# A change to a kernel

A Trainium2 kernel in raw Bass for eight cores. Each change is traced through the code before it is run; then its result is given, and at the end why.

## The inputs

From the reference program:

~~~python
D_MODEL = 1024
BATCH = 1
SEQ = 512
DEPTH = 1
HEAD_DIM = 64
RET_HEADS = 8
SWA_Q_HEADS = 8
SWA_KV_HEADS = 2
SWA_GROUP = SWA_Q_HEADS // SWA_KV_HEADS
RET_WIDTH = RET_HEADS * HEAD_DIM
SWA_Q_WIDTH = SWA_Q_HEADS * HEAD_DIM
SWA_KV_WIDTH = SWA_KV_HEADS * HEAD_DIM
MIX_WIDTH = RET_WIDTH + SWA_Q_WIDTH
IN_SPLITS = (RET_WIDTH, RET_WIDTH, RET_WIDTH, RET_WIDTH, SWA_Q_WIDTH, SWA_KV_WIDTH, SWA_KV_WIDTH)
IN_WIDTH = sum(IN_SPLITS)
RET_CHUNK = 128
ROPE_BASE = 10000.0
WINDOW = 128
SWA_BLOCK = 128
PEER_HEADS = 8
PEER_KEYS = 128
PEER_EXPERTS = PEER_KEYS * PEER_KEYS
PEER_QDIM = 256
PEER_HALF = PEER_QDIM // 2
PEER_TOPK = 16
PEER_TOKEN_BLOCK = 128
PLE_DIM = 256
EPS = 1e-6
kernel_name = "hybrid_retention_swa_peer_block"
_drawn_inputs = setup_inputs
def setup_inputs(seed: int = 0) -> dict:
    key = jax.random.key(seed)
    ks = jax.random.split(key, 16)
    f32 = jnp.float32
    nrm = lambda k, shape, scale: jax.random.normal(k, shape, f32) * scale
    return {
        "x": nrm(ks[0], (BATCH, SEQ, D_MODEL), 1.0),
        "p": nrm(ks[1], (DEPTH, BATCH, SEQ, PLE_DIM), 1.0),
        "g_mix": 1.0 + nrm(ks[2], (DEPTH, D_MODEL), 0.02),
        "w_in": nrm(ks[3], (DEPTH, D_MODEL, IN_WIDTH), D_MODEL ** -0.5),
        "q_norm": 1.0 + nrm(ks[4], (DEPTH, HEAD_DIM), 0.02),
        "k_norm": 1.0 + nrm(ks[5], (DEPTH, HEAD_DIM), 0.02),
        "sinks": nrm(ks[6], (DEPTH, SWA_Q_HEADS), 0.5),
        "w_out": nrm(ks[7], (DEPTH, MIX_WIDTH, D_MODEL), MIX_WIDTH ** -0.5),
        "g_ffn": 1.0 + nrm(ks[8], (DEPTH, D_MODEL), 0.02),
        "peer_w_query": nrm(ks[9], (DEPTH, D_MODEL, PEER_HEADS * PEER_QDIM), D_MODEL ** -0.5),
        "peer_sub_keys": nrm(ks[10], (DEPTH, 2, PEER_KEYS, PEER_HALF), PEER_HALF ** -0.5),
        "peer_u": nrm(ks[11], (DEPTH, PEER_EXPERTS, D_MODEL), D_MODEL ** -0.5),
        "peer_v": nrm(ks[12], (DEPTH, PEER_EXPERTS, D_MODEL), 0.3),
        "g_ple": 1.0 + nrm(ks[13], (DEPTH, D_MODEL), 0.02),
        "w_ple_gate": nrm(ks[14], (DEPTH, D_MODEL, D_MODEL), D_MODEL ** -0.5),
        "w_ple_proj": nrm(ks[15], (DEPTH, PLE_DIM, D_MODEL), PLE_DIM ** -0.5),
    }
def setup_inputs(seed=0):
    import zlib
    import numpy as np
    out = dict(_drawn_inputs(seed))
    spreads = {}
    factors = {'q_norm': 8.0, 'k_norm': 7.856, 'sinks': 64.0, 'g_ffn': 3.023, 'g_ple': 49.04}
    for name, (base, spread) in spreads.items():
        noise = np.random.default_rng([zlib.crc32(name.encode()), seed]).standard_normal(out[name].shape)
        drawn = base * np.exp(spread * noise) if base else spread * noise
        out[name] = __import__('jax').numpy.asarray(drawn.astype(out[name].dtype))
    for name, factor in factors.items():
        out[name] = (out[name] * factor).astype(out[name].dtype)
    return out
~~~

## The kernel

This version passes the check below. Parts that the changes do not touch are left out, as marked.

~~~python
from contextlib import ExitStack
import concourse.bass as bass
from concourse import mybir
F32 = mybir.dt.float32
F32R = mybir.dt.float32r
U32 = mybir.dt.uint32
I32 = mybir.dt.int32
ALU = mybir.AluOpType
ACT = mybir.ActivationFunctionType
AX = mybir.AxisListType
CORES = 8
P = 128
D = 1024
SEQ = 512
OWN = SEQ // CORES
TB = SEQ // P
KC = D // P
HC = KC // 2
HD = 64
RH = 8
KVH = 2
HH = RH // 2
RW = RH * HD
BANK = 512
HB = BANK // 2
PH = 8
KEYS = 128
TOPK = 16
BATCHES = 2
BT = OWN // BATCHES
QUARTERS = P // BT
QW = D // QUARTERS
QH = PH // QUARTERS
ROUNDS = BATCHES * QH
STEPS = ROUNDS * TOPK
BATCH_STEPS = STEPS // BATCHES
PLE = 256
PC = PLE // P
EPS = 1e-6
NEG = -3.0e38
SCALE = float(HD) ** -0.5
UNIT = HC * BANK
U_K, U_S, U_SKV, U_Q, U_G, U_V, U_O, U_WQ = 0, 2, 4, 5, 7, 9, 11, 15
U_GATE = U_WQ + 2 * (2 * PH * KEYS // BANK)
U_PLE = U_GATE + 4
UNITS = U_PLE + 1
RAW = 9
SPLIT = (U_K, U_K + 1, U_SKV, U_V, U_V + 1)
PAIRS = 2
BY_CHUNK = (U_K, U_K + 1)
POOL_LO = (U_V + 1,)
W_PIECES = (slice(0, 2), slice(2, HC))
X_PIECES = W_PIECES + (slice(HC, KC),)
ROWS = 13
class Chain:
    def __init__(self, eng, sem):
        self.eng, self.sem, self.n = eng, sem, 0
    def step(self, ins):
        ins.then_inc(self.sem, 1)
        self.n += 1
    def settle(self):
        self.eng.wait_ge(self.sem, self.n)
class Shared:
    def __init__(self, sb, sem):
        self.ident, self.fold = sb("ident", [P, P]), sb("fold", [P, P])
        self.own, self.x1 = sb("own", [P, BATCHES, QW]), sb("x1", [P, BATCHES, QW])
        self.xT_own = self.own[:, :, :].rearrange("p b (c t) -> p (b c) t", t=OWN)
        self.ownT = sb("ownT", [P, KC, OWN])
        self.kq = sb("kq", [P, TB, RW])
        self.gcol = sb("gcol", [P, 3, KC])
        self.keys, self.pT = sb("keys", [P, 2, KEYS]), sb("pT", [P, PC, OWN])
        self.sq2, self.ms2, self.inv2, self.rstd2 = (sb(n, [P, BATCHES]) for n in ("sq2", "ms2", "inv2", "rstd2"))
        self.mT = sb("mT", [P, KC, OWN])
        self.output_full, self.x1_done, self.x1T_full, self.x1T_done = (
            sem(n) for n in ("output_full", "x1_done", "x1T_full", "x1T_done"))
        self.sq2_done, self.ms2_full, self.inv2_done = (sem(n) for n in ("sq2_done", "ms2_full", "inv2_done"))
class Weights:
    def __init__(self, nc, sb, sem, wts, shared):
        def at_next(name, shape, dt):
            base = (nc.sbuf_base + 31) // 32 * 32
            return sb(name, shape, dt), base
        def over(name, base):
            return nc.alloc_sbuf_tensor_at(f"over_{name}", [P, UNIT], F32, offset=base)[:, :]
        self.wts = wts
        self.hT, hT_base = at_next("hT", [P, 2 * KC * TB * P], F32R)
        raw = [sb(f"w_raw{i}", [P, UNIT])[:, :] for i in range(RAW)]
        self.hi, hi_base = zip(*[at_next(f"w_hi{i}", [P, UNIT], F32R) for i in range(PAIRS)])
        self.lo, lo_base = zip(*[at_next(f"w_lo{i}", [P, UNIT], F32R) for i in range(PAIRS)])
        self.landed = [sem(f"w_landed{u}") for u in range(UNITS)]
        self.first_landed = [sem(f"w_first_landed{i}") for i in range(len(W_PIECES))]
        self.chunk_hi, self.chunk_lo = sem("w_chunk_hi"), sem("w_chunk_lo")
        self.hi_done, self.dve_lo, self.pool_lo, self.used = (
            sem(n) for n in ("w_hi_done", "w_lo_by_vector", "w_lo_by_gpsimd", "w_used"))
        places = [raw[u % RAW] for u in range(2 * RAW + 2)]
        places += [over("hi1", hi_base[1]), over("lo1", lo_base[1]), over("hi0", hi_base[0])]
        places += [over(f"tokens{i}", hT_base + i * UNIT * 4) for i in range(4)]
        places += [shared.kq[:, :, :].rearrange("p b d -> p (b d)")]
        self.place = dict(enumerate(places))
        self.free = [self.place[u] for u in range(U_O, U_WQ)]
        self.free_late = [self.place[u] for u in range(U_WQ, 2 * RAW + 2)]
    def wait_lo(self, eng, u):
        s = SPLIT.index(u) + 1
        by_pool = sum(v in POOL_LO for v in SPLIT[:s])
        if u in POOL_LO:
            eng.wait_ge(self.pool_lo, by_pool)
        else:
            eng.wait_ge(self.dve_lo, s - by_pool - len(BY_CHUNK))
    def wait_hi(self, eng, u):
        eng.wait_ge(self.hi_done, SPLIT.index(u) + 1 - len(BY_CHUNK))
    def load_first(self, sp, i):
        at = slice(W_PIECES[i].start * BANK, W_PIECES[i].stop * BANK)
        sp.dma_start(self.place[U_K][:, at], self.wts[U_K][:, at]).then_inc(self.first_landed[i], 16)
    def load(self, sp, u):
        if RAW <= u < 2 * RAW + 2:
            if u - RAW in BY_CHUNK:
                sp.wait_ge(self.chunk_lo, HC * (u - RAW - U_K + 1))
            elif u - RAW in SPLIT:
                self.wait_lo(sp, u - RAW)
            else:
                sp.wait_ge(self.used, u - RAW + 1)
        elif u in (2 * RAW + 2, 2 * RAW + 3):
            sp.wait_ge(self.used, U_V + 1)
        elif 2 * RAW + 4 <= u < U_PLE:
            sp.wait_ge(self.used, U_V + 2)
        sp.dma_start(self.place[u], self.wts[u]).then_inc(self.landed[u], 16)
    def split_chunk_hi(self, act, k):
        u, c = U_K + k // HC, k % HC
        at = slice(c * BANK, (c + 1) * BANK)
        if u == U_K:
            act.wait_ge(self.first_landed[[c < piece.stop for piece in W_PIECES].index(True)], 16)
        else:
            act.wait_ge(self.landed[u], 16)
        act.activation(self.hi[u - U_K][:, at], self.place[u][:, at], ACT.Copy).then_inc(self.chunk_hi, 1)
    def split_chunk_lo(self, dve, k):
        u, c = U_K + k // HC, k % HC
        at = slice(c * BANK, (c + 1) * BANK)
        dve.wait_ge(self.chunk_hi, k + 1)
        dve.tensor_tensor(self.lo[u - U_K][:, at], self.place[u][:, at], self.hi[u - U_K][:, at].bitcast(F32), ALU.subtract)\
           .then_inc(self.chunk_lo, 1)
    def split_hi(self, act, u):
        s = SPLIT.index(u)
        act.wait_ge(self.landed[u], 16)
        if s >= PAIRS:
            act.wait_ge(self.used, SPLIT[s - PAIRS] + 1)
        act.activation(self.hi[s % PAIRS][:, :], self.place[u], ACT.Copy).then_inc(self.hi_done, 1)
    def split_lo(self, eng, u, by_pool=False):
        assert by_pool == (u in POOL_LO)
        self.wait_hi(eng, u)
        s = SPLIT.index(u) % PAIRS
        eng.tensor_tensor(self.lo[s][:, :], self.place[u], self.hi[s][:, :].bitcast(F32), ALU.subtract)\
           .then_inc(self.pool_lo if by_pool else self.dve_lo, 1)
    def part(self, u, c, width=BANK):
        at, s = slice(c * width, (c + 1) * width), SPLIT.index(u) % PAIRS
        return self.hi[s][:, at], self.lo[s][:, at]
def split_product(pe, out, pairs, start, stop, low_made):
    last, many = None, len(pairs)
    for n, ((ah, al), (bh, _)) in enumerate(pairs):
        pe.matmul(out, ah, bh, start=(start and n == 0), stop=False)
        pe.matmul(out, al, bh, start=False, stop=False)
    low_made()
    for n, ((ah, _), (_, bl)) in enumerate(pairs):
        last = pe.matmul(out, ah, bl, start=False, stop=(stop and n == many - 1))
    return last
def half(n):
    return slice(n * OWN, (n + 1) * OWN)
def own_product(pe, w, out, a, u0, done=None):
    for h in range(2):
        pe.wait_ge(w.landed[u0 + h], 16)
        for c in range(HC):
            for n in range(2):
                last = pe.matmul(out[half(n), 0:HB], a[:, h * HC + c, :],
                                 w.place[u0 + h][:, c * BANK + n * HB:c * BANK + (n + 1) * HB],
                                 start=(h + c == 0), stop=(h == 1 and c == HC - 1))
        if done is not None:
            last.then_inc(done, 1)
    return last
def turned(bank):
    return bank.rearrange("p (c n t) -> p n c t", n=2, t=OWN)
def quarter(n):
    return slice(n * BT, (n + 1) * BT)
def batch(n):
    return slice(n * BT, (n + 1) * BT)
def batch_product(pe, out, aT, unit, chunks, ends, cols=slice(0, QW)):
    for k in chunks:
        for q in range(QUARTERS):
            at = k % HC * BANK + q % 2 * QW
            last = pe.matmul(out[quarter(q), 0:cols.stop - cols.start], aT[:, k, :],
                             unit(q // 2, k // HC)[:, at + cols.start:at + cols.stop], start=(k == ends[0]), stop=(k == ends[1]))
    return last
def turn_batch(pe, out, src, ident):
    for c in range(2):
        last = pe.transpose(out[:, c * P:(c + 1) * P], src[:, c * P:(c + 1) * P], ident[:, :])
    return last
def keep_turned_batch(dve, to, bank, gain):
    return dve.tensor_tensor(to.rearrange("p (q c) t -> p c q t", c=2),
                             bank[:, 0:2 * P].rearrange("p (c q t) -> p c q t", c=2, q=QUARTERS),
                             gain.rearrange("p (q c) -> p c q", c=2).unsqueeze(3).broadcast_to([P, 2, QUARTERS, BT]), ALU.mult)
def output_bank(psum, b):
    return psum[1 - b]
def output_product(pe, psum, w, mT, chunks, b):
    for k in chunks:
        for n in range(2):
            pe.wait_ge(w.landed[U_O + n + (0 if k >= HC else 2)], 16)
        last = batch_product(pe, output_bank(psum, b), mT[:, :, batch(b)],
                             lambda panel, h: w.place[U_O + panel + 2 - 2 * h], (k,), (HC, HC - 1))
    return last
def add_own(pe, psum, shared, b):
    for c in range(2):
        for q in range(QUARTERS):
            pe.matmul(output_bank(psum, b)[quarter(q), c * P:(c + 1) * P], shared.xT_own[:, 2 * q + c, batch(b)],
                      shared.ident[:, :], start=False, stop=False)
def keep_x1(dve, psum, shared, b):
    dve.wait_ge(shared.output_full, b + 1)
    dve.tensor_copy(shared.x1[:, b, :], output_bank(psum, b)[:, 0:QW]).then_inc(shared.x1_done, 1)
def square_batch(act, shared, b, scratch):
    act.wait_ge(shared.x1_done, b + 1)
    act.activation(scratch, shared.x1[:, b, :], ACT.Square, scale=float(D) ** -0.5, accum_out=shared.sq2[:, b:b + 1])\
       .then_inc(shared.sq2_done, 1)
def mean_square_batch(pe, bank, shared, b):
    pe.wait_ge(shared.sq2_done, b + 1)
    pe.matmul(bank[:, b:b + 1], shared.fold[:, :], shared.sq2[:, b:b + 1], start=True, stop=True).then_inc(shared.ms2_full, 1)
def inverse_batch(dve, bank, shared, b, chain):
    dve.wait_ge(shared.ms2_full, b + 1)
    chain.step(dve.tensor_scalar(shared.ms2[:, b:b + 1], bank[:, b:b + 1], EPS, None, ALU.add))
    chain.settle()
    dve.reciprocal(shared.inv2[:, b:b + 1], shared.ms2[:, b:b + 1]).then_inc(shared.inv2_done, 1)
def root_batch(act, shared, b):
    act.wait_ge(shared.inv2_done, b + 1)
    return act.activation(shared.rstd2[:, b:b + 1], shared.inv2[:, b:b + 1], ACT.Sqrt)
def query_bank(psum, r):
    return psum[(6, 7, 6, 5)[r]]
def query_unit(w, g):
    return lambda panel, h: w.place[U_WQ + 2 * QH * g + 2 * panel + h]
def hybrid_layer(nc, xT_win, x_own, g_cols, wts, qk_gain, sinks, ident_c, fold_c, cos_c, sin_c, decay_c, wq_c, wk_c,
                 mask_c, keys_t, uv, p_t, out):
    with ExitStack() as ctx:
        def sb(name, shape, dt=F32):
            return ctx.enter_context(nc.sbuf_tensor(name, shape, dt))
        def sem(name):
            return ctx.enter_context(nc.semaphore(name))
        psum = [ctx.enter_context(nc.psum_tensor(f"bank{i}", [P, BANK], F32)) for i in range(8)]
        b = Shared(sb, sem)
        w = Weights(nc, sb, sem, wts, b)
        first = (b.gcol[:, :, :], g_cols)
        late = [(b.keys[:, :, :], keys_t), (b.pT[:, :, :], p_t)]
        mixer(nc, sem, psum, w, b, xT_win, first, qk_gain, sinks, cos_c, sin_c, wq_c, wk_c, mask_c, late)
        experts(nc, sem, psum, w, b, uv, out)
def mixer(nc, sem, psum, w, shared, xT_win, first, qk_gain, sinks, cos_c, sin_c, wq_c, wk_c, mask_c, late):
    ORDER = (3, 2, 1, 0)
    WAKE = 7
    NB = TB + 1
    HALF = HD // 2
    OLDEST = OWN
    with ExitStack() as ctx:
        def sb(name, shape, dt=F32):
            return ctx.enter_context(nc.sbuf_tensor(name, shape, dt))
        ident, fold, own, x1, ownT, kq, gcol = (
            shared.ident, shared.fold, shared.own, shared.x1, shared.ownT, shared.kq, shared.gcol)
        space = sb("space", [P, (TB + 3) * D])
        xT = space[:, 0:KC * SEQ].rearrange("p (c t) -> p c t", c=KC)
        sq_sum = space[:, KC * SEQ:(KC + 1) * SEQ]
        ones = sb("ones", [P, 1])
        taken = [0]
        def later(*shape):
            size = 1
            for n in shape:
                size *= n
            at = space[:, taken[0]:taken[0] + size]
            taken[0] += size
            assert taken[0] <= (TB + 3) * D
            return at.rearrange("p (a b) -> p a b", a=shape[0]) if len(shape) == 2 else \
                at.rearrange("p (a b c) -> p a b c", a=shape[0], b=shape[1])
        hT_hi, hT_lo = (w.hT[:, i * KC * TB * P:(i + 1) * KC * TB * P].rearrange("p (c t) -> p c t", c=KC) for i in range(2))
        ms, inv_ms, rstd = (sb(n, [P, NB]) for n in ("ms", "inv_ms", "rstd"))
        NG = HH + 2 * KVH
        sqk, sqk_sq = sb("sqk", [P, NG, HD]), sb("sqk_sq", [P, NG, HD])
        sv = sb("sv", [P, 2, KVH * HD])
        qk_stat = sb("qk_stat", [P, 4, NG])
        gqk = sb("gqk", [P, 3])
        mask, sink = sb("mask", [P, 2 * P - OLDEST]), sb("sink", [P, HH])
        masked = sb("masked", [P, HH, 2 * P])
        turned_kq = [[t.rearrange("p h (x d) -> p h x d", x=2) for t in pair] for pair in
                     ([masked[:, 2 * i:2 * i + 2, :].rearrange("p a (b d) -> p (a b) d", d=HD) for i in range(2)],
                      [t[:, 0:HH, :] for t in (sqk, sqk_sq)])]
        prob = masked
        probT = later(HH, 2, P)
        st = sb("window_stats", [P, 8, HH])
        top, m, negm, sink_gap, sink_e, row_sum, den, rden = (st[:, i, :] for i in range(8))
        mixS = sb("mixS", [P, HH, HD])
        rq = sb("rq", [P, HH * HD])
        v = later(TB, RW)
        sqT, skT = v[:, 0, 0:HH * OWN].rearrange("p (k t) -> p k t", k=HH), v[:, 0, HH * OWN:RW]
        kw = later(TB - 1, RW)
        cos, sin = sb("cos", [P, NB, HALF]), sb("sin", [P, NB, HALF])
        wq, wk, wq_inv = sb("wq", [P, HH, OWN]), sb("wk", [P, TB - 1, RH]), sb("wq_inv", [P, HH])
        grid, grid_f, fold_bits = sb("grid", [P, P], I32), sb("grid_f", [P, P]), sb("fold_bits", [P, P], U32)
        causal = sb("causal", [P, OWN])
        rkT, rqT, rqwT = later(HH, P), later(HH, OWN), later(HH, OWN)
        attn = later(RH, OWN)
        state = later(HH, P)
        ret = later(HH, HD)
        silu = sb("silu", [P, HH, HD])
        rs = sb("ret_stats", [P, 3, HH])
        head_stats, moments = sb("head_stats", [P, HH, 6]), sb("moments", [P, HH, 2])
        mT = shared.mT
        x_landed = [sem(f"x_landed{i}") for i in range(len(X_PIECES))]
        first_landed, const_landed, score_const_landed, late_landed = (
            sem(n) for n in ("first_landed", "const_landed", "score_const_landed", "late_landed"))
        zeros_set, tables_made, rk_weighted = (sem(n) for n in ("zeros_set", "tables_made", "rk_weighted"))
        pool_made = sem("pool_made")
        GRID, ONES, X_KEPT, STATE_ZEROS, OLDEST_ZEROS = range(1, 6)
        inv_done, qk_inv_done, qk_root_done, ret_inv_done, ret_root_done = (
            sem(n) for n in ("inv_done", "qk_inv_done", "qk_root_done", "ret_inv_done", "ret_root_done"))
        sq_done, sq_summed, ms_full, rstd_done, hT_hi_done, hT_lo_done, ownT_done = (
            sem(n) for n in ("sq_done", "sq_summed", "ms_full", "rstd_done", "hT_hi_done", "hT_lo_done", "ownT_done"))
        sqk_kept, qk_ready, qkT_full, qkT_kept = (
            sem(n) for n in ("sqk_kept", "qk_ready", "qkT_full", "qkT_kept"))
        gqk_done, score_full, masked_done, negm_done, exp_done, probT_full, probT_kept, av_full, rden_done, mixS_done = (
            sem(n) for n in ("gqk_done", "score_full", "masked_done", "negm_done", "exp_done", "probT_full",
                             "probT_kept", "av_full", "rden_done", "mixS_done"))
        k_full, kq_kept, rotated, kw_done, silu_done = (
            sem(n) for n in ("k_full", "kq_kept", "rotated", "kw_done", "silu_done"))
        rkT_full, rkT_kept, rqT_full, rqT_kept, rqw_done, rscore_full, attn_done = (
            sem(n) for n in ("rkT_full", "rkT_kept", "rqT_full", "rqT_kept", "rqw_done", "rscore_full", "attn_done"))
        v_full, v_kept, state_full, state_kept, ret_full, mixR_done = (
            sem(n) for n in ("v_full", "v_kept", "state_full", "state_kept", "ret_full", "mixR_done"))
        mixT_full, mT_done, steps = (sem(n) for n in ("mixT_full", "mT_done", "mixer_steps"))
        consts = [(cos[:, :, :], cos_c), (sin[:, :, :], sin_c), (gqk[:, 0:2], qk_gain), (wk[:, :, :], wk_c)]
        score_consts = [(mask[:, :], mask_c[:, OLDEST:2 * P]), (sink[:, :], sinks), (wq[:, :, :], wq_c)]
        ALL_CONSTS, ALL_SCORE_CONSTS, ALL_LATE = 16 * len(consts), 16 * len(score_consts), 16 * len(late)
        block = ctx.enter_context(nc.Block())
        def tokens(b):
            return slice(b * P, (b + 1) * P)
        def h_part(c, b):
            return hT_hi[:, c, tokens(b)], hT_lo[:, c, tokens(b)]
        def kv_bank(b):
            return psum[(1, 0, 3, 2)[b]]
        def score_bank(k):
            return psum[6 + k // 2]
        WINDOW_Q, WINDOW_KV, WINDOW_T, RET_Q, RET_G, MIX_T = (psum[i] for i in (6, 7, 4, 5, 2, 5))
        MS1, STATE, MS2 = (psum[i] for i in (4, 4, 5))
        X1T = psum[2]
        @block.sync
        def _(sp):
            def load_x(i):
                sp.dma_start(xT[:, X_PIECES[i], :], xT_win[:, X_PIECES[i], :]).then_inc(x_landed[i], 16)
            for i in range(len(W_PIECES)):
                load_x(i)
                w.load_first(sp, i)
            load_x(len(W_PIECES))
            for u in range(U_K + 1, U_SKV + 1):
                w.load(sp, u)
            for dst, src in consts:
                sp.dma_start(dst, src).then_inc(const_landed, 16)
            for u in range(U_SKV + 1, U_G):
                w.load(sp, u)
            for dst, src in score_consts:
                sp.dma_start(dst, src).then_inc(score_const_landed, 16)
            for u in range(U_G, U_O):
                w.load(sp, u)
            for dst, src in late:
                sp.dma_start(dst, src).then_inc(late_landed, 16)
            for u in range(U_O, U_WQ + 3):
                w.load(sp, u)
            sp.wait_ge(kw_done, TB - 1)
            sp.wait_ge(rkT_full, 1)
            w.load(sp, U_PLE)
            for u in range(U_WQ + 3, U_PLE):
                w.load(sp, u)
        @block.tensor
        def _(pe):
            def window_kv(b):
                w.wait_hi(pe, U_SKV)
                at = (3 - b) * 2 * P
                return split_product(pe, WINDOW_KV[:, at:at + 2 * P],
                                     [(h_part(c, b), w.part(U_SKV, c, 2 * P)) for c in range(KC)],
                                     True, True, lambda: w.wait_lo(pe, U_SKV))
            def wake():
                pe.wait_ge(zeros_set, 1)
                for n in range(WAKE):
                    pe.matmul(MS1[:, :], masked[:, 0, 0:P], masked[:, 0:2, :].rearrange("p a b -> p (a b)"), start=True,
                              stop=True)
            def key_chunks(ks, blocks):
                for k in ks:
                    at = slice(k % HC * BANK, (k % HC + 1) * BANK)
                    for x, high in ((hT_hi, w.hi), (hT_lo, w.hi), (hT_hi, w.lo)):
                        pe.wait_ge(hT_hi_done if x is hT_hi else hT_lo_done, k + 1)
                        pe.wait_ge(w.chunk_hi if high is w.hi else w.chunk_lo, k + 1)
                        for b in blocks:
                            last = pe.matmul(kv_bank(b)[:, :], x[:, k, tokens(b)], high[k // HC][:, at],
                                             start=(k == 0 and x is hT_hi and high is w.hi),
                                             stop=(k == KC - 1 and high is w.lo))
                return last
            def mean_squares():
                pe.wait_ge(pool_made, ONES)
                pe.wait_ge(sq_summed, 1)
                own = slice(SEQ - OWN, SEQ)
                for col, at, to in [(b, tokens(b), slice(0, P)) for b in range(TB)] + [(TB, own, half(n)) for n in range(2)]:
                    last = pe.matmul(MS1[to, col:col + 1], sq_sum[:, at], ones[:, :], start=True, stop=True)
                last.then_inc(ms_full, 1)
            def project(u, b, bank, h):
                w.wait_hi(pe, u)
                return split_product(pe, bank[:, :], [(h_part(h * HC + c, b), w.part(u, c)) for c in range(HC)],
                                     h == 0, h == 1, lambda: w.wait_lo(pe, u))
            def turn_window():
                pe.wait_ge(tables_made, 1)
                pe.wait_ge(qk_ready, 1)
                for n in range(NG // 2):
                    last = pe.transpose(WINDOW_T[:, n * P:(n + 1) * P], sqk[:, 2 * n:2 * n + 2, :]
                                        .rearrange("p h d -> p (h d)"), ident[:, :])
                last.then_inc(qkT_full, 1)
            def window_scores():
                pe.wait_ge(qkT_kept, 2)
                for k in range(HH):
                    for kv in range(KVH):
                        last = pe.matmul(score_bank(k)[half(kv), k % 2 * 2 * P + OLDEST:(k % 2 + 1) * 2 * P],
                                         sqT[half(kv), k, :], skT[half(kv), OLDEST:2 * P], start=True, stop=True)
                    if k % 2:
                        last.then_inc(score_full, 1)
# ... lines 420 to 428 left out
            def window_outputs():
                pe.wait_ge(probT_kept, 2)
                for k in range(HH):
                    for kb in range(2):
                        for kv in range(KVH):
                            last = pe.matmul(WINDOW_T[half(kv), k * HD:(k + 1) * HD], probT[:, k, kb, half(kv)],
                                             sv[:, kb, kv * HD:(kv + 1) * HD], start=(kb == 0), stop=(kb == 1))
                last.then_inc(av_full, 1)
            def turn_mixed(src):
                for c in range(2):
                    last = pe.transpose(MIX_T[:, c * P:(c + 1) * P], src[:, 2 * c:2 * c + 2, :]
                                        .rearrange("p h d -> p (h d)"), ident[:, :])
                last.then_inc(mixT_full, 1)
            def output(chunks, batches):
                for k in chunks:
                    for b in batches:
                        last = output_product(pe, psum, w, mT, (k,), b)
                return last
# ... lines 447 to 528 left out
            for n in range(2 * QH):
                pe.wait_ge(w.landed[U_WQ + n], 16)
            pe.wait_ge(shared.x1T_done, 1)
            batch_product(pe, query_bank(psum, 0), ownT[:, :, batch(0)], query_unit(w, 0), range(HC), (0, KC - 1))
# ... lines 533 to 537 left out
        def _(act):
            def hT_high(c):
                act.wait_ge(x_landed[[c < piece.stop for piece in X_PIECES].index(True)], 16)
                act.activation(hT_hi[:, c, :], xT[:, c, :], ACT.Copy, scale=gcol[:, 0, c:c + 1]).then_inc(hT_hi_done, 1)
            def keep(dst, bank, b, done):
                act.activation(dst, bank, ACT.Copy, scale=rstd[:, b:b + 1]).then_inc(done, 1)
            def keep_keys(n, b):
                if b:
                    act.wait_ge(k_full, n + 1)
                else:
                    act.wait_ge(w.used, U_K + 2)
                keep(kq[:, b, :], kv_bank(b)[:, :], b, kq_kept)
            def keep_values(b):
                if b < TB - 1:
                    act.wait_ge(v_full, b + 1)
                else:
                    act.wait_ge(w.used, U_V + 2)
                keep(v[:, b, :], kv_bank(b)[:, :], b, v_kept)
            def keep_mixed(n):
                act.wait_ge(mixT_full, n + 1)
                c0 = (1 - n) * HC
                act.activation(mT[:, c0:c0 + HC, :].rearrange("p (n c) t -> p n c t", n=2), turned(MIX_T[:, 0:2 * P]), ACT.Copy)\
                   .then_inc(mT_done, 1)
# ... lines 561 to 601 left out
            act.wait_ge(w.used, U_G + 2)
            act.activation(silu[:, :, :].rearrange("p h d -> p (h d)"), RET_G[:, 0:HB], ACT.Silu, scale=rstd[:, TB:NB])\
               .then_inc(silu_done, 1)
            act.preload_act_table(ACT.Exp)
# ... lines 606 to 637 left out
        def _(pool):
            def weigh_keys(b):
                pool.wait_ge(rotated, TB - b)
                pool.tensor_tensor(kw[:, b, :].rearrange("p (h d) -> p h d", d=HD),
                                   kq[:, b, :].rearrange("p (h d) -> p h d", d=HD),
                                   wk[:, b, :].unsqueeze(2).broadcast_to([P, RH, HD]), ALU.mult).then_inc(kw_done, 1)
            pool.iota(grid[:, :], pattern=[[1, P]], base=P, channel_multiplier=-1).then_inc(pool_made, 1)
            pool.memset(ones[:, :], 1.0).then_inc(pool_made, 1)
            for landed in x_landed:
                pool.wait_ge(landed, 16)
            pool.tensor_copy(shared.xT_own, xT[:, :, SEQ - OWN:SEQ]).then_inc(pool_made, 1)
            pool.wait_ge(ms_full, 1)
            pool.memset(state[:, :, :], 0.0).then_inc(pool_made, 1)
            pool.wait_ge(const_landed, ALL_CONSTS)
            for b in (2, 1, 0):
                weigh_keys(b)
            pool.wait_ge(rotated, TB)
            pool.memset(prob[:, :, 0:OLDEST], 0.0).then_inc(pool_made, 1)
            w.split_lo(pool, U_V + 1, True)
        @block.vector
        def _(dve):
            chain = Chain(dve, steps)
            def hT_low(c):
                dve.wait_ge(hT_hi_done, c + 1)
                dve.scalar_tensor_tensor(out=hT_lo[:, c, :], in0=xT[:, c, :], scalar=gcol[:, 0, c:c + 1],
                                         in1=hT_hi[:, c, :].bitcast(F32), op0=ALU.mult, op1=ALU.subtract)\
                   .then_inc(hT_lo_done, 1)
# ... lines 665 to 678 left out
            def make_tables():
                dve.wait_ge(pool_made, GRID)
                chain.step(dve.tensor_copy(grid_f[:, :], grid[:, :]))
                chain.step(dve.tensor_scalar(fold_bits[:, :], grid[:, :].bitcast(U32), BT - 1, None, ALU.bitwise_and))
                chain.settle()
                dve.tensor_scalar(ident[:, :], grid_f[:, :], float(P), None, ALU.is_equal).then_inc(tables_made, 1)
                chain.step(dve.tensor_scalar(causal[:, :], grid_f[:, 0:OWN], float(OWN), None, ALU.is_ge))
                chain.settle()
                chain.step(dve.tensor_copy(grid_f[:, :], fold_bits[:, :]))
                chain.settle()
                dve.tensor_scalar(fold[:, :], grid_f[:, :], 0.0, None, ALU.is_equal).then_inc(tables_made, 1)
            dve.memset(masked[:, 0:2, :], 0.0).then_inc(zeros_set, 1)
            make_tables()
# ... lines 692 to 774 left out
                chain.step(dve.bn_stats(head_stats[:, h, :], outputs[:, h, :]))
            chain.settle()
            for h in range(HH):
                chain.step(dve.bn_aggr(moments[:, h, :], head_stats[:, h, :]))
            chain.settle()
            chain.step(dve.tensor_scalar(var, moments[:, :, 1], EPS, None, ALU.add))
            chain.step(dve.tensor_tensor(ret[:, :, :], outputs, mean, ALU.subtract))
            dve.wait_ge(silu_done, 1)
            chain.settle()
            dve.reciprocal(inv, var).then_inc(ret_inv_done, 1)
            chain.step(dve.tensor_tensor(silu[:, :, :], silu[:, :, :], ret[:, :, :], ALU.mult))
            dve.wait_ge(ret_root_done, 1)
            chain.settle()
            dve.tensor_tensor(ret[:, :, :], silu[:, :, :], inv_dev.unsqueeze(2).broadcast_to([P, HH, HD]), ALU.mult)\
               .then_inc(mixR_done, 1)
            dve.wait_ge(late_landed, ALL_LATE)
            keep_x1(dve, psum, shared, 0)
            dve.wait_ge(shared.x1T_full, 1)
            keep_turned_batch(dve, ownT[:, :, batch(0)], X1T, gcol[:, 1, :]).then_inc(shared.x1T_done, 1)
            inverse_batch(dve, MS2, shared, 0, chain)
def experts(nc, sem, psum, w, shared, uv, out):
    BEGIN = (0, 0, 12, 26)
    COPY_AT = 20
    EMBED_AT = (BATCH_STEPS - 2, STEPS - 4)
    AWAKE = {STEPS - 8: 3, STEPS - 7: 3, STEPS - 6: 2, STEPS - 5: 2, STEPS - 4: 1, STEPS - 3: 2}
    LAST = 2
    HALF_PICKS = TOPK // 2
    HANDED_ON = (0, 1, HALF_PICKS)
    FEW = HALF_PICKS * HALF_PICKS
    with ExitStack() as ctx:
        def sb(name, shape, dt=F32):
            return ctx.enter_context(nc.sbuf_tensor(name, shape, dt))
        ident, fold, x1, ownT, gcol, keys = (
            shared.ident, shared.fold, shared.x1, shared.ownT, shared.gcol, shared.keys)
        h2 = [sb(f"h2_{b}", [P, D]) for b in range(BATCHES)]
        q_sb, qT = sb("q_sb", [P, QW]), sb("qT", [P, 2, P])
        top_s, top_i, top_f = sb("top_s", [P, 2, TOPK]), sb("top_i", [P, 2, TOPK], U32), sb("top_f", [P, 2, TOPK])
        rest = sb("rest", [P, 2, KEYS])
        few, few_idx = (sb(n, [P, HALF_PICKS, HALF_PICKS]) for n in ("few", "few_idx"))
        cand = sb("cand", [P, TOPK, TOPK])
        few_hit = sb("few_hit", [P, HALF_PICKS, FEW])
        best, pos = sb("best", [P, TOPK]), sb("pos", [P, TOPK], U32)
        few_pos, few_sel = sb("few_pos", [P, HALF_PICKS]), sb("few_sel", [P, HALF_PICKS])
        pos_ab, pos_f = sb("pos_ab", [P, 2, HALF_PICKS], U32), sb("pos_f", [P, 2, HALF_PICKS])
        iota_i, iota = sb("iota_i", [P, FEW], I32), sb("iota", [P, FEW])
        hit, sel = sb("hit", [P, 2, HALF_PICKS, TOPK]), sb("sel", [P, 2, HALF_PICKS])
        negb, expd, total, inv = sb("negb", [P, 1]), sb("expd", [P, TOPK]), sb("total", [P, 1]), sb("inv", [P, 1])
        idx = sb("idx", [P, STEPS], U32)
        row_idx = sb("row_idx", [P, 2, LAST], U32)
        gate = sb("gate", [P, STEPS])
        dots, gelu = sb("dots", [P, STEPS]), sb("gelu", [P, STEPS])
        fresh = [sb(f"rows{i}", [P, 2 * D])[:, :] for i in range(ROWS - len(w.free + w.free_late))]
        rows = fresh + w.free + w.free_late
        diag = [sb(f"diag{i}", [P, BT]) for i in range(4)]
        sq3 = sb("sq3", [P, BATCHES])
        ms3, inv3, rstd3 = (sb(n, [P, BATCHES]) for n in ("ms3", "inv3", "rstd3"))
        x2, h3T, emb = x1, ownT, shared.own
        sig, squares = ([h2[0][:, (2 * i + n) * QW:(2 * i + n + 1) * QW] for n in range(BATCHES)] for i in range(2))
        zeros = few_hit[:, :, :].rearrange("p k i -> p (k i)")
        PIECES = ((slice(0, QW),), (slice(0, P), slice(P, QW)))
        x1_copied = sem("x1_copied")
        panel_full, q_kept, qT_full, qT_done, sc_full, sc_read = (
            sem(n) for n in ("panel_full", "q_kept", "qT_full", "qT_done", "sc_full", "sc_read"))
        last_u, last_v = ([sem(f"last_{x}_landed{i}") for i in range(LAST)] for x in "uv")
        row_idx_done, rstd2_done = sem("row_idx_done"), sem("second_rstd2_done")
        iota_done, negb_done, exp_done, idx_done, gate_done, steps = (
            sem(n) for n in ("iota_done", "negb_done", "gate_exp", "idx_done", "gate_done", "expert_steps"))
        landed = [sem(f"rows_landed{i}") for i in range(ROWS)]
        h2_done, dot_done, gelu_done, diag_done, y_done = (
            sem(n) for n in ("h2_done", "dot_done", "gelu_done", "diag_done", "y_done"))
        emb_full, emb_kept, zeros_set, x2_done, sq3_done, ms3_full, inv3_done, rstd3_done = (
            sem(n) for n in ("emb_full", "emb_kept", "last_zeros_set", "x2_done", "sq3_done", "ms3_full", "inv3_done", "rstd3_done"))
        x2T_full, h3T_done, gate_full, sig_done, mul_done, out_done, stored = (
            sem(n) for n in ("x2T_full", "h3T_done", "gate_full", "sig_done", "mul_done", "out_done", "stored"))
        block = ctx.enter_context(nc.Block())
        def sc_bank(r):
            return psum[r % 2]
        QT, Y, COPY, X1T, X2T, MS, EMB = psum[4], (psum[2], psum[3]), (psum[1], psum[3]), psum[5], (psum[4], psum[7]), psum[5], psum[0]
        GATE_BANKS, IDLE = (psum[6], psum[1]), psum[7]
        FIRST_QT, FIRST_SCORES, MS2 = (psum[4], psum[5]), (psum[2], psum[6]), psum[0]
        BLOCKS = [slice(c * P, (c + 1) * P) for c in range(2)]
        pieces = [(b, i) for b in range(BATCHES) for i in range(len(PIECES[b]))]
        @block.sync
        def _(sp):
            for n, (b, i) in enumerate(pieces):
                cols = PIECES[b][i]
                sp.wait_ge(out_done, n + 1)
                sp.dma_start(out[:, b, cols], x2[:, b, cols]).then_inc(stored, 16)
            sp.wait_ge(stored, 16 * len(pieces))
        @block.gpsimd
        def _(pool):
            pool.iota(iota_i[:, :], pattern=[[1, FEW]], base=0, channel_multiplier=0).then_inc(iota_done, 1)
            for j in range(STEPS - LAST):
                if j % TOPK in HANDED_ON:
                    pool.wait_ge(idx_done, j // TOPK * len(HANDED_ON) + HANDED_ON.index(j % TOPK) + 1)
                if j == len(fresh):
                    pool.wait_ge(shared.output_full, BATCHES)
                if j == ROWS - len(w.free_late):
                    pool.wait_ge(panel_full, ROUNDS - 1)
                if j >= ROWS:
                    pool.wait_ge(y_done, j - ROWS + 1)
                pool.indirect_dma_start(rows[j % ROWS], None, uv, bass.IndirectOffsetOnAxis(idx[:, j:j + 1], 0))\
                    .then_inc(landed[j % ROWS], 16)
            pool.wait_ge(row_idx_done, 2)
            for k, sems in enumerate((last_u, last_v)):
                for i in range(LAST):
                    j = STEPS - LAST + i
                    pool.wait_ge(y_done, j - ROWS + 1)
                    pool.indirect_dma_start(rows[j % ROWS][:, k * D:(k + 1) * D], None, uv.rearrange("e (k d) -> (e k) d", k=2),
                                            bass.IndirectOffsetOnAxis(row_idx[:, k, i:i + 1], 0)).then_inc(sems[i], 16)
        @block.tensor
        def _(pe):
            def turn_first_queries():
                for p in range(2):
                    pe.wait_ge(q_kept, p + 1)
                    pe.transpose(FIRST_QT[p][:, 0:P], q_sb[:, p * P:(p + 1) * P], ident[:, :]).then_inc(qT_full, 1)
            def first_scores():
                for p in range(2):
                    pe.wait_ge(qT_done, p + 1)
                    pe.matmul(FIRST_SCORES[p][:, 0:KEYS], qT[:, p, :], keys[:, p, :], start=True, stop=True).then_inc(sc_full, 1)
            def turn_queries(r):
                pe.wait_ge(q_kept, r + 2)
                pe.wait_ge(qT_done, r + 1)
                for p in range(2):
                    last = pe.transpose(QT[:, p * P:(p + 1) * P], q_sb[:, p * P:(p + 1) * P], ident[:, :])
                last.then_inc(qT_full, 1)
            def scores(r):
                pe.wait_ge(qT_done, r + 2)
                if r >= 2:
                    pe.wait_ge(sc_read, r - 1)
                if r % 2:
                    pe.wait_ge(h2_done, r + 1)
                for p in range(2):
                    last = pe.matmul(sc_bank(r)[:, p * KEYS:(p + 1) * KEYS], qT[:, p, :], keys[:, p, :], start=True, stop=True)
                last.then_inc(sc_full, 1)
            def copy(b):
                if b:
                    pe.wait_ge(sc_read, 2)
                for k in range(KC):
                    for q in range(QUARTERS):
                        last = pe.matmul(COPY[k // HC][quarter(q), k % HC * P:(k % HC + 1) * P], ownT[:, k, batch(b)],
                                         ident[:, :], start=True, stop=True)
                last.then_inc(x1_copied, 1)
            def embedding(b):
                pe.wait_ge(w.landed[U_PLE], 16)
                for c in range(PC):
                    for q in range(QUARTERS):
                        at = c * D + q * QW
                        last = pe.matmul(EMB[quarter(q), b * QW:(b + 1) * QW], shared.pT[:, c, batch(b)],
                                         w.place[U_PLE][:, at:at + QW], start=(c == 0), stop=(c == PC - 1))
                last.then_inc(emb_full, 1)
            def turn_residual(b):
                for c, cols in enumerate(BLOCKS):
                    pe.wait_ge(x2_done, 2 * b + c + 1)
                    pe.transpose(X2T[c][:, 0:P], x2[:, b, cols], ident[:, :]).then_inc(x2T_full, 1)
            def gate_products(b):
                for u in range(U_GATE, U_GATE + 4):
                    pe.wait_ge(w.landed[u], 16)
                def product(i, chunks):
                    return batch_product(pe, GATE_BANKS[i], h3T[:, :, batch(b)],
                                         lambda panel, h: w.place[U_GATE + 2 * panel + h], chunks, (0, KC - 1), PIECES[b][i])
# ... lines 936 to 941 left out
                product(0, range(1, KC, 2)).then_inc(gate_full, 1)
                for i in range(1, len(PIECES[b])):
                    product(i, range(0, KC, 2))
                    product(i, range(1, KC, 2)).then_inc(gate_full, 1)
            def keep_awake(products):
                pe.wait_ge(zeros_set, 1)
                for n in range(products):
                    pe.matmul(IDLE[:, :], zeros[:, 0:P], zeros, start=True, stop=True)
# ... lines 950 to 954 left out
            for r in range(1, ROUNDS):
# ... lines 956 to 962 left out
                if g:
                    for u in range(U_WQ + 2 * QH * g, U_WQ + 2 * QH * (g + 1)):
                        pe.wait_ge(w.landed[u], 16)
                batch_product(pe, query_bank(psum, r), ownT[:, :, batch(b)], query_unit(w, g), range(KC), (0, KC - 1))\
                    .then_inc(panel_full, 1)
            for j in range(STEPS):
# ... lines 969 to 983 left out
                for q in range(QUARTERS):
                    at = D + q * QW
                    last = pe.matmul(Y[b][quarter(q), 0:QW], diag[j % 4][:, :], rows[j % ROWS][:, at:at + QW],
                                     start=first, stop=last_step)
                last.then_inc(y_done, 1)
# ... lines 989 to 996 left out
            def keep_first_queries():
                for p in range(2):
                    at = slice(p * P, (p + 1) * P)
                    act.activation(q_sb[:, at], query_bank(psum, 0)[:, at], ACT.Copy, scale=shared.rstd2[:, 0:1]).then_inc(q_kept, 1)
            def keep_queries(r):
                act.wait_ge(panel_full, r)
                act.wait_ge(qT_full, r + 1)
                act.activation(q_sb[:, :], query_bank(psum, r)[:, 0:QW], ACT.Copy,
                               scale=shared.rstd2[:, r // QH:r // QH + 1]).then_inc(q_kept, 1)
            def exponentials(r):
                act.wait_ge(negb_done, r + 1)
                act.activation(expd[:, :], best[:, :], ACT.Exp, bias=negb[:, :], accum_out=total[:, :])\
                   .then_inc(exp_done, 1)
            def keep_embedding(b):
                act.wait_ge(emb_full, b + 1)
                act.activation(emb[:, b, :], EMB[:, b * QW:(b + 1) * QW], ACT.Copy).then_inc(emb_kept, 1)
            def square(b):
                act.wait_ge(x2_done, 2 * (b + 1))
                act.activation(squares[b], x2[:, b, :], ACT.Square, scale=float(D) ** -0.5, accum_out=sq3[:, b:b + 1])\
                   .then_inc(sq3_done, 1)
# ... lines 1017 to 1025 left out
            def norm(b):
                act.wait_ge(x1_copied, b + 1)
                for n in range(2):
                    act.activation(h2[b][:, n * BANK:(n + 1) * BANK], COPY[n][:, :], ACT.Copy, scale=shared.rstd2[:, b:b + 1])\
                       .then_inc(h2_done, 1)
# ... lines 1031 to 1058 left out
        def _(dve):
# ... lines 1060 to 1062 left out
            def keep_first_turned():
                for p in range(2):
                    dve.wait_ge(qT_full, p + 1)
                    dve.tensor_copy(qT[:, p, :], FIRST_QT[p][:, 0:P]).then_inc(qT_done, 1)
            def keep_turned(r):
                dve.wait_ge(qT_full, r + 2)
                dve.wait_ge(sc_full, r + 1)
                dve.tensor_copy(qT[:, :, :].rearrange("p a t -> p (a t)"), QT[:, 0:2 * P]).then_inc(qT_done, 1)
# ... lines 1071 to 1089 left out
            def sums(to, wide):
                chain.step(dve.tensor_tensor(to, top_s[:, 0, 0:wide].unsqueeze(2).broadcast_to([P, wide, wide]),
                                             top_s[:, 1, 0:wide].unsqueeze(1).broadcast_to([P, wide, wide]), ALU.add))
# ... lines 1093 to 1160 left out
            def dot(j):
                if j >= STEPS - LAST:
                    dve.wait_ge(last_u[j - STEPS + LAST], 16)
                else:
                    dve.wait_ge(landed[j % ROWS], 16 * (j // ROWS + 1))
                u = rows[j % ROWS][:, 0:D]
                dve.scalar_tensor_tensor(out=u, in0=u, scalar=1.0, in1=h2[j // BATCH_STEPS][:, :],
                                         op0=ALU.mult, op1=ALU.mult, accum_out=dots[:, j:j + 1]).then_inc(dot_done, 1)
            def weigh(j):
                dve.wait_ge(gelu_done, j + 1)
                if j >= 4:
                    dve.wait_ge(y_done, j - 3)
                dve.tensor_scalar(diag[j % 4][:, :], fold[:, 0:BT], gelu[:, j:j + 1], gate[:, j:j + 1], ALU.mult,
                                  ALU.mult).then_inc(diag_done, 1)
            keep_first_turned()
            route(0)
            def residual(b):
                dve.wait_ge(y_done, BATCH_STEPS * (b + 1))
                for cols in BLOCKS:
                    dve.tensor_tensor(x2[:, b, cols], Y[b][:, cols], x1[:, b, cols], ALU.add).then_inc(x2_done, 1)
            def keep_residual(b):
                for c in range(2):
                    dve.wait_ge(x2T_full, 2 * b + c + 1)
                    dve.tensor_tensor(h3T[:, c::2, batch(b)], X2T[c][:, 0:P].rearrange("p (q t) -> p q t", q=QUARTERS),
                                      gcol[:, 2, c::2].unsqueeze(2).broadcast_to([P, QUARTERS, BT]), ALU.mult)\
                       .then_inc(h3T_done, 1)
            def inverse(b):
                dve.wait_ge(ms3_full, b + 1)
                chain.step(dve.tensor_scalar(ms3[:, b:b + 1], MS[:, 0:1], EPS, None, ALU.add))
                chain.settle()
                dve.reciprocal(inv3[:, b:b + 1], ms3[:, b:b + 1]).then_inc(inv3_done, 1)
            def finish(b):
                dve.wait_ge(emb_kept, b + 1)
                for i, cols in enumerate(PIECES[b]):
                    n = pieces.index((b, i)) + 1
                    dve.wait_ge(sig_done, n)
                    dve.tensor_tensor(sig[b][:, cols], sig[b][:, cols], emb[:, b, cols], ALU.mult).then_inc(mul_done, 1)
                    dve.wait_ge(mul_done, n)
                    dve.tensor_tensor(x2[:, b, cols], x2[:, b, cols], sig[b][:, cols], ALU.add).then_inc(out_done, 1)
            for j in range(STEPS):
# ... lines 1201 to 1207 left out
                if j == BEGIN[-1] + 2:
                    last = idx[:, STEPS - LAST:STEPS]
                    dve.wait_ge(idx_done, len(HANDED_ON) * ROUNDS)
                    dve.tensor_scalar(row_idx[:, 0, :], last, 1, None, ALU.logical_shift_left).then_inc(row_idx_done, 1)
                    dve.tensor_scalar(row_idx[:, 1, :], last, 1, 1, ALU.logical_shift_left, ALU.bitwise_or)\
# ... lines 1213 to 1229 left out
def kernel(x, p, g_mix, w_in, q_norm, k_norm, sinks, w_out, g_ffn,
# ... lines 1231 to 1235 left out
    def half_panels(mat):
        mat = np.asarray(mat)
        n = mat.shape[1] // BANK
        return mat.reshape(2, HC, P, n, BANK).transpose(3, 0, 2, 1, 4).reshape(2 * n, P, UNIT)
    w_in0, w_out0, wq0 = np.asarray(w_in)[0], np.asarray(w_out)[0], np.asarray(peer_w_query)[0]
    rq, rk, rv, rg, sq, skv = np.split(w_in0, np.cumsum([RW, RW, RW, RW, KVH * HH * HD]), axis=1)
    sq = sq.reshape(D, KVH, HH, HD).transpose(0, 2, 1, 3).reshape(D, KVH * HH * HD)
    skv = skv.reshape(KC, P, 2 * KVH * HD).transpose(1, 0, 2).reshape(1, P, UNIT)
    w_o = half_panels(w_out0)[[1, 3, 0, 2]]
    wq = wq0.reshape(D, QUARTERS, QH, 2 * KEYS).transpose(0, 2, 1, 3).reshape(D, 2 * PH * KEYS)
    ple = np.asarray(w_ple_proj)[0].reshape(PC, P, D).transpose(1, 0, 2).reshape(1, P, UNIT)
    wts = np.concatenate([half_panels(rk), half_panels(sq), skv, half_panels(rq), half_panels(rg), half_panels(rv),
                          w_o, half_panels(wq), half_panels(np.asarray(w_ple_gate)[0]), ple])
# ... lines 1249 to 1254 left out
    before = (TB - 1) * P - 1 - (np.arange(TB - 1)[None, :] * P + j[:, None])
# ... lines 1256 to 1261 left out
    same = {
        "g_cols": np.stack([np.asarray(g)[0] for g in (g_mix, g_ffn, g_ple)]).reshape(3, KC, P).transpose(2, 0, 1),
        "wts": wts,
        "qk_gain": np.stack([np.tile(np.asarray(g)[0], 2) for g in (q_norm, k_norm)], axis=1),
# ... lines 1266 to 1273 left out
    for core in range(CORES):
# ... lines 1275 to 1282 left out
        own_maps = {
# ... lines 1284 to 1286 left out
            "mask_c": np.tile(mask, (2, 1)).astype(f32),
# ... lines 1288 to 1291 left out
    args = {n: nc.dram_tensor(n, a.shape, mybir.dt.from_np(a.dtype), kind="ExternalInput").ap()
            for n, a in maps[0].items()}
    out = nc.dram_tensor("out", (P, BATCHES, QW), F32, kind="ExternalOutput").ap()
# ... lines 1295 to 1299 left out
~~~

## The check

Each version is built for the chip and then run in the instruction-level simulator with its race detector on. The run must end, and the outputs must be finite and agree with the reference within bounds. A version can fail by a data race, a semaphore race, a deadlock, NaN or inf, wrong values, a read of memory that it has not written, or a refusal by the build. The simulator fills memory that was never written with NaN and refuses most reads of bytes that still belong to an earlier tile.

## Change 1, to the kernel above

~~~diff
--- before.py
+++ after.py
@@ -45,6 +45,7 @@
 U_PLE = U_GATE + 4
 UNITS = U_PLE + 1
 RAW = 9
+U_EARLY = 2 * RAW
 SPLIT = (U_K, U_K + 1, U_SKV, U_V, U_V + 1)
 PAIRS = 2
 BY_CHUNK = (U_K, U_K + 1)
@@ -91,11 +92,12 @@
         self.chunk_hi, self.chunk_lo = sem("w_chunk_hi"), sem("w_chunk_lo")
         self.hi_done, self.dve_lo, self.pool_lo, self.used = (
             sem(n) for n in ("w_hi_done", "w_lo_by_vector", "w_lo_by_gpsimd", "w_used"))
-        places = [raw[u % RAW] for u in range(2 * RAW + 2)]
+        places = [raw[u % RAW] for u in range(2 * RAW)] + [sb("w_early", [P, UNIT])[:, :], raw[1]]
         places += [over("hi1", hi_base[1]), over("lo1", lo_base[1]), over("hi0", hi_base[0])]
         places += [over(f"tokens{i}", hT_base + i * UNIT * 4) for i in range(4)]
         places += [shared.kq[:, :, :].rearrange("p b d -> p (b d)")]
         self.place = dict(enumerate(places))
+        self.after_values = [raw[0]]
         self.free = [self.place[u] for u in range(U_O, U_WQ)]
         self.free_late = [self.place[u] for u in range(U_WQ, 2 * RAW + 2)]
     def wait_lo(self, eng, u):
@@ -111,7 +113,7 @@
         at = slice(W_PIECES[i].start * BANK, W_PIECES[i].stop * BANK)
         sp.dma_start(self.place[U_K][:, at], self.wts[U_K][:, at]).then_inc(self.first_landed[i], 16)
     def load(self, sp, u):
-        if RAW <= u < 2 * RAW + 2:
+        if RAW <= u < 2 * RAW + 2 and u != U_EARLY:
             if u - RAW in BY_CHUNK:
                 sp.wait_ge(self.chunk_lo, HC * (u - RAW - U_K + 1))
             elif u - RAW in SPLIT:
@@ -360,12 +362,12 @@
                 w.load(sp, u)
             for dst, src in late:
                 sp.dma_start(dst, src).then_inc(late_landed, 16)
-            for u in range(U_O, U_WQ + 3):
+            for u in range(U_O, U_EARLY + 1):
                 w.load(sp, u)
             sp.wait_ge(kw_done, TB - 1)
             sp.wait_ge(rkT_full, 1)
             w.load(sp, U_PLE)
-            for u in range(U_WQ + 3, U_PLE):
+            for u in range(U_EARLY + 1, U_PLE):
                 w.load(sp, u)
         @block.tensor
         def _(pe):
@@ -823,8 +825,8 @@
         row_idx = sb("row_idx", [P, 2, LAST], U32)
         gate = sb("gate", [P, STEPS])
         dots, gelu = sb("dots", [P, STEPS]), sb("gelu", [P, STEPS])
-        fresh = [sb(f"rows{i}", [P, 2 * D])[:, :] for i in range(ROWS - len(w.free + w.free_late))]
-        rows = fresh + w.free + w.free_late
+        fresh = [sb(f"rows{i}", [P, 2 * D])[:, :] for i in range(ROWS - len(w.after_values + w.free + w.free_late))]
+        rows = fresh + w.after_values + w.free + w.free_late
         diag = [sb(f"diag{i}", [P, BT]) for i in range(4)]
         sq3 = sb("sq3", [P, BATCHES])
         ms3, inv3, rstd3 = (sb(n, [P, BATCHES]) for n in ("ms3", "inv3", "rstd3"))
@@ -867,7 +869,7 @@
             for j in range(STEPS - LAST):
                 if j % TOPK in HANDED_ON:
                     pool.wait_ge(idx_done, j // TOPK * len(HANDED_ON) + HANDED_ON.index(j % TOPK) + 1)
-                if j == len(fresh):
+                if j == len(fresh + w.after_values):
                     pool.wait_ge(shared.output_full, BATCHES)
                 if j == ROWS - len(w.free_late):
                     pool.wait_ge(panel_full, ROUNDS - 1)
~~~

### Trace

1. The diff, hunk by hunk.
   - Constants: `U_EARLY = 2 * RAW` = 18.
   - `Weights.__init__`: place[18] moves from raw[0] to a new tensor `w_early` [P, 2048] F32. place[19] is raw[1], named outright. `after_values = [raw[0]]`.
   - `Weights.load`: unit 18 skips the wait branch.
   - SP stream: unit 18 is loaded before `kw_done`, `rkT_full` and U_PLE, not after them.
   - `experts` buffers: `fresh` counts after_values, and `rows` has raw[0] put in after it.
   - Pool stream: the `output_full` wait sits at `len(fresh + w.after_values)`.

2. Unit numbers. U_V = 9, 10; U_O = 11..14; U_WQ = 15..22, because `2 * PH * KEYS // BANK` = 4 panels of two halves; U_GATE = 23..26; U_PLE = 27. The list `places` has 18 + 2 entries, then 3, 4 and 1, which is 28 = UNITS as before. Entries 20 to 27 keep their numbers, so nothing shifts.

3. Does the load of 18 overwrite live bytes? For u = 18, `if RAW <= u < 2 * RAW + 2 and u != U_EARLY` is false. The tests `u in (20, 21)` and `22 <= u < 27` are false too. The DMA is issued with no wait into `w_early`, which no earlier unit names. Its context is the outer `ctx` of `hybrid_layer`, so neither inner stack overlaps it. The readers are `query_unit(w, 0)` with 15 + 2*panel + h, up to 18, behind `pe.wait_ge(w.landed[U_WQ + n], 16)` for n = 0..3. That wait covers n = 3, unit 18.

4. Did the dropped wait protect something later on SP? The old load of 18 ran `wait_lo(sp, 9)`. Unit 19 still waits through `self.wait_lo(sp, 10)`, pool_lo >= 1, before raw[1] is overwritten. Units 20 and 21 wait `used >= 10`; units 22..26 wait `used >= 11`. U_PLE writes kq and keeps `kw_done >= 3` and `rkT_full >= 1` in front of it. Each overwritten region has its own wait.

5. Could the new SP order hang? The loads before the `kw_done` wait are now 11..18. Unit 17 waits `used >= 9`, as before, and 18 adds no wait. The next trips are 27, then 19..26. Each `landed[u]` still receives one increment of 16: the ranges 11..18, 27 and 19..26 neither repeat nor skip a unit.

6. The rows. `w.free` is raw[2..5]; `w.free_late` is place[15..19] = raw[6], raw[7], raw[8], w_early, raw[1], length 5. `fresh` has 13 - 10 = 3 entries. Thus rows[0..2] are fresh, rows[3] is raw[0], rows[4..7] are free and rows[8..12] free_late: 13 entries, with free and free_late at their old indices.

7. Gather trips. At j = 0 Pool waits `idx_done`. At j = 3 it writes raw[0]. At j = 4 = len(fresh + after_values) it waits `output_full >= 2` before raw[2]. At j = 8 = 13 - 5 it waits `panel_full >= 3`, so w_early at j = 11 follows the wait on the query products. At j = 13 `y_done >= 1` guards row 0 and at j = 16 `y_done >= 4` guards row 3. At the last, j = 63, row 63 % 13 = 11 is written after `y_done >= 51`.

8. Is raw[0] idle at j = 3? Its last tenant is now unit 9. Its readers are `split_hi` (Scalar) and `split_lo` (Vector). `split_lo` waits `hi_done`, so the Scalar read precedes it. PE waits `dve_lo` inside `split_product` through `low_made`, before the products of U_V that raise `used`, and the value and retention chain hands results back to Vector through semaphores before routing. Routing then raises `idx_done`, on which Pool waits. The body of route is left out; the printed wait `pool.wait_ge(idx_done, ...)` nevertheless comes first for j = 0. The race suspicion on raw[0] is answered by `split_lo`'s `dve_lo` increment and this wait.

9. Space in `experts`. One 8192-byte `fresh` goes and one 8192-byte `w_early` comes, so that total does not move. The mixer has no `fresh` to give up, yet it now runs with `w_early` allocated: 8192 bytes more at its peak. That total has to be formed. Starts are taken at multiples of 32, as `at_next` does with `(nc.sbuf_base + 31) // 32 * 32`.

10. Shared, bytes per partition: ident and fold 1024, own and x1 4096, ownT 2048, kq 8192, gcol 96, keys 1024, pT 512, four statistics 4*32 = 128, mT 2048. Sum 19168.
    Weights: hT 32768, raw 9*8192 = 73728, hi 16384, lo 16384, w_early 8192. Sum 147456. Running total 166624.

11. Mixer: space 7*1024*4 = 28672 (195296); ones 32 and three norms 96 (195424); sqk and sqk_sq 4096 (199520); sv 1024 (200544); qk_stat 128 and gqk 32 (200704); mask 192*4 = 768 and sink 32 (201504); masked 4096 (205600); window_stats 128, mixS 1024, rq 1024 (207776); cos and sin 1280 (209056); wq 1024, wk 96, wq_inv 32 (210208); grid, grid_f, fold_bits 1536 (211744); causal 256 (212000); silu 1024 (213024); ret_stats 64, head_stats 96, moments 32 (213216). The `later` buffers lie inside `space` and add nothing.

12. The limit. The Trainium skill's SBUF page gives 224 KiB active less 16 KiB of DMA-descriptor scratch, about 208 KiB usable: 212992 bytes. The mixer needs 213216, which is 224 bytes over. Before the change it needed 205024 and fitted.
    Cross-check on `experts`: Shared and the old Weights are 158432. Its own tensors come to 51776, of which four fresh rows are 32768. The total of 210208 fits before and after, so the passing kernel agrees with this limit.

13. How firm is the excess? Without rounding of starts the mixer would need 228 bytes less, 212988, just 4 bytes under the limit. The code's own rounding in `at_next` says that starts are rounded, since `over` relies on that base being the tensor's true address. Any constant placed ahead by the builder would add to the sum. The lines of `kernel` where the limit could be set otherwise are left out.

14. Weighing. Ordering, counts and indices of the change hold; the riskiest new access, the gather into raw[0] at j = 3, is covered by the `idx_done` chain. What stands against the version is the mixer's peak, 224 bytes beyond the 208 KiB. It would be met first and on every schedule, since the allocation is made at build time. The forecast is a refusal for lack of SBUF space, with some doubt over the exact limit.

Verdict before the run: the build refuses it (chance of passing: 36 in 100).

### Result

The version was refused by the build.

~~~text
AssertionError: ran out of SBUF while allocating tensor silu (dt.float32[128, 4, 64]); need 1024B, have 832B (base=228512, top=229344)
  line 1297, in kernel: hybrid_layer(nc, out=out, **args)
  line 248, in hybrid_layer: mixer(nc, sem, psum, w, b, xT_win, first, qk_gain, sinks, cos_c, sin_c, wq_c, wk_c, mask_c, late)
  line 304, in mixer: silu = sb("silu", [P, HH, HD])
  line 258, in sb: return ctx.enter_context(nc.sbuf_tensor(name, shape, dt))
~~~

## Trying a fix

Step 12 found this: `w_early` overfills the mixer. The base 228512 is step 11's 212000 plus 16512 placed ahead; `silu` needs 1024 of 832 bytes, and three tensors need 192 more. The 384 missing fit by moving `silu` into the 256 elements that `later` leaves in `space`.

~~~diff
--- before.py
+++ after.py
@@ -302,5 +302,5 @@
         state = later(HH, P)
         ret = later(HH, HD)
-        silu = sb("silu", [P, HH, HD])
+        silu = later(HH, HD)
         rs = sb("ret_stats", [P, 3, HH])
         head_stats, moments = sb("head_stats", [P, HH, 6]), sb("moments", [P, HH, 2])
~~~

The mixer then ends at 228704, below 229344. The `later` buffers total 6912 elements; `silu` brings them to exactly 7168, which the assertion admits. Its slice lies beyond `xT` and `sq_sum`. Left-out square scratch may likely use it, but the Silu activation reads `rstd`, derived after `ms_full`, so that use should be over. A hidden ordering fault around `raw[0]` remains a small risk. Chance of passing: 89 in 100.

The patched version passed the check.

The run confirms that `silu` fits in the last 256 elements of `space` and that the whole version passes, the gather into `raw[0]` included; it was not run on a chip. The patch cures the fault: the 1024 bytes are no longer demanded. It keeps all of change 1 and adds no wait, but leaves `later` no room. That left-out code may use this slice as square scratch was a guess.

## Why change 1 failed

Tensors of one context add up with all that an outer context still holds, and the build refuses the first that passes the top; the Trainium skill's SBUF page gives about 208 KiB usable. Before the change unit 18 shared `raw[0]`, so it cost no bytes, and the mixer ended 7808 bytes below the top. The dropped `fresh` row is allocated only after the mixer's context has closed.

On a chip. The build refuses this version, so no program exists and nothing reaches a chip.

The trace in hindsight. The forecast was right, and by the real cause. Steps 9 to 12 decided it, and the sums of 212000 before `silu` and 213216 in all recount correctly.

Step 12 is false in "212992 bytes" and "224 bytes over": the message's figures leave 229344 - 16512 = 212832, so the excess is 384. Step 14 repeats the false 224. Step 13's "4 bytes under the limit" falls with it: 212988 exceeds 212832 by 156.

The result settles step 13's doubts: 128 bytes beyond the scratch lie below the printed tensors, and top is 32 below 224 KiB. Step 8 rested partly on the left-out route; the patched version ran the gather into `raw[0]` and passed, which agrees with that step.

To carry over. When a change trades a buffer of a later phase for one allocated in the outer context, add up the peak of each phase separately in bytes, with rounded starts, and leave room for small reservations beyond the SBUF page's 16 KiB.
